# A change to a kernel

A Trainium2 kernel in raw Bass. Each change is traced through the code before it is run; then its result is given, and at the end why.

## The inputs

From the reference program:

~~~python
D_MODEL = 1024
BATCH = 1
SEQ = 256
DEPTH = 4
N_MIXERS = 3
EPS = 1e-6
SB_HEAD_DIM = 64
SB_HEADS = D_MODEL // SB_HEAD_DIM
Q_BLOCK = 128
CHUNK = 128
SG_WIDTH = D_MODEL
SG_GROUPS = 8
SG_HEAD_DIM = SG_WIDTH // SG_GROUPS
SSM_GROUP = 16
SSM_GROUPS = D_MODEL // SSM_GROUP
SSM_STATE = 64
DT_MIN = 1e-3
DT_MAX = 1e-1
D_FF = 2816
CONV_K = 3
N_A = (DEPTH + 2) // 3
N_B = (DEPTH + 1) // 3
N_C = DEPTH // 3
DEPTH_2 = 1
HEAD_DIM = 64
ROPE_DIM = HEAD_DIM // 4
ROPE_THETA = 500000.0
NORM_EPS = 1e-6
ATTN_SCALE = HEAD_DIM ** -0.5
NSA_HEADS = 8
NSA_GROUPS = 2
NSA_REP = NSA_HEADS // NSA_GROUPS
CMP_LEN = 32
CMP_STRIDE = 16
CMP_HIDDEN = 256
SEL_BLOCK = 64
SEL_TOPN = 8
WINDOW = 512
WIN_QBLOCK = 128
NSA_QCHUNK = 64
MOBA_HEADS = 8
MOBA_BLOCK = 256
MOBA_TOPK = 3
MOBA_QCHUNK = 16
PAD_MULT = 256
D_FF_2 = ((-(-8 * D_MODEL // 3)) + 255) // 256 * 256
PLE_DIM = 256
IN_COLS = sum(IN_SPLITS)
IN_CUTS = tuple(int(c) for c in np.cumsum(IN_SPLITS)[:-1])
def setup_inputs(seed=0):
    out = dict(first_inputs(seed))
    for name, value in second_inputs(seed + 1).items():
        if name != "x":
            out[name + "_2"] = value
    return out
def setup_inputs(seed=0):
    import zlib
    import numpy as np
    out = dict(_drawn_inputs(seed))
    spreads = {}
    factors = {'sg_norm_g': 2.926,
     'ssm_lam_re': 8.0,
     'ssm_log_dt': 2.749,
     'ssm_b_re': 3.601,
     'ssm_b_im': 3.583,
     'ssm_c_re': 3.63,
     'ssm_c_im': 3.501,
     'ffn_conv_b': 4.392,
     'nsa_q_gain_2': 6.33,
     'nsa_kc_gain_2': 8.0,
     'nsa_ks_gain_2': 8.0,
     'nsa_kw_gain_2': 8.0,
     'nsa_pe_k_2': 8.0,
     'nsa_pe_v_2': 3.957,
     'moba_q_gain_2': 6.347,
     'moba_k_gain_2': 7.138,
     'g_ple_2': 3.645}
    for name, (base, spread) in spreads.items():
        noise = np.random.default_rng([zlib.crc32(name.encode()), seed]).standard_normal(out[name].shape)
        drawn = base * np.exp(spread * noise) if base else spread * noise
        out[name] = __import__('jax').numpy.asarray(drawn.astype(out[name].dtype))
    for name, factor in factors.items():
        out[name] = (out[name] * factor).astype(out[name].dtype)
    return out
~~~

## The kernel

This version passes the check below. Parts that the changes do not touch are left out, as marked.

~~~python
from contextlib import ExitStack
import numpy as np
import concourse.bass as bass
from concourse import mybir
ALU = mybir.AluOpType
ACT_F = mybir.ActivationFunctionType
AX = mybir.AxisListType
F32 = mybir.dt.float32
F32R = mybir.dt.float32r
I32 = mybir.dt.int32
P = 128
T = 256
# ... lines 13 to 18 left out
NRAW = 4
NHL = 3
# ... lines 21 to 57 left out
class Signals:
    def __init__(self):
        self.handle, self.count, self.value, self.final = {}, {}, {}, False
    def up(self, name, *key, by=1):
        of = SEMAPHORE.get(name, name)
        n = self.count.get(of, 0) + by
        self.count[of] = n
        assert self.value.get((name, key), n if self.final else None) == (n if self.final else None), (name, key)
        self.value[name, key] = n
        return self.handle.get(of), by
    def on(self, name, *key):
        return SEMAPHORE.get(name, name), self.value[name, key] if self.final else 0
    def settle(self, handles):
        self.handle, self.count, self.final = handles, {}, True
class Nop:
    def then_inc(self, sem, by):
        return self
# ... lines 75 to 78 left out
    def wait_ge(self, name, value):
        if self.e is not None and self.seen.get(name, 0) < value:
            self.seen[name] = value
            self.e.wait_ge(self.sig.handle[name], value)
# ... lines 83 to 86 left out
    def activation(self, *a, **k):
        return NOP if self.e is None else self.e.activation(*a, **k)
    def preload_act_table_set(self, *a, **k):
        return NOP if self.e is None else self.e.preload_act_table_set(*a, **k)
    def tensor_tensor(self, *a, **k):
        return NOP if self.e is None else self.e.tensor_tensor(*a, **k)
# ... lines 93 to 112 left out
    def dma_start(self, *a, **k):
        return NOP if self.e is None else self.e.dma_start(*a, **k)
# ... lines 115 to 126 left out
def weight_plan(A):
    plan = []
    def tile(key, src, k, n):
        plan.append((key, src, k, n))
# ... lines 131 to 142 left out
        up, dn = (A["ffn_w_up"][l], A["ffn_w_down"][l]) if l < 4 else (A["w_ffn_in_2"][0], A["w_ffn_out_2"][0])
# ... lines 144 to 146 left out
                    tile(("up", l, s, blk), rows(up, 0, 8, s * DFF + blk * 256, s * DFF + (blk + 1) * 256), 8, 256)
# ... lines 148 to 181 left out
    def ple():
        tile(("pp",), rows(A["w_ple_proj_2"][0], 0, 2, 0, D), 2, D)
        for c in range(4):
            tile(("pg", c), rows(A["w_ple_gate_2"][0], 0, 8, c * 256, (c + 1) * 256), 8, 256)
    stick("stick0", 0), ffn(0), gating(), ffn(1), s5(), ffn(2), stick("stick1", 1), ffn(3), second(), ffn(4), ple()
# ... lines 187 to 189 left out
class Net:
    def __init__(self, nc, A, out, stack):
        self.nc, self.A, self.out = nc, A, out
        self.sig = Signals()
        self.up, self.on = self.sig.up, self.sig.on
        def sb(name, shape, dt=F32):
            return stack.enter_context(nc.sbuf_tensor(name, shape, dt))
        self.raw = [sb(f"raw{i}", [P, 2048]) for i in range(NRAW)]
        self.whi = [sb(f"whi{i}", [P, 2048], F32R) for i in range(NHL)]
        self.wlo = [sb(f"wlo{i}", [P, 2048], F32R) for i in range(NHL)]
        self.x = sb("xres", [P, 2, D])
        self.xh = sb("xh", [P, KT, T], F32R)
        self.xl = sb("xl", [P, KT, T], F32R)
        self.oh = sb("oh", [P, KT, T], F32R)
        self.ol = sb("ol", [P, KT, T], F32R)
        self.ar = sb("arena", [P, 10240])
        self.ar2 = sb("arena2", [P, 9216])
        self.ident = sb("ident", [P, P])
        self.ntri = sb("ntri", [P, P])
        self.nones = sb("nones", [P, P])
        self.gt = sb("gt", [P, 112])
        self.cv = sb("cv", [P, 704])
        self.sm = sb("sm", [P, 640])
        self.p2 = sb("p2", [P, 512])
        self.hpi = sb("hpi", [P, 1])
        self.mhalf = sb("mhalf", [P, 64])
        self.B = [stack.enter_context(nc.psum_tensor(f"ps{i}", [P, 512], F32)) for i in range(8)]
        self.tabs = nc.dram_tensor("tabs", [8, P, 2048], F32, kind="Internal").ap()
        self.tabv = self.tabs.rearrange("j p (q c t) -> j p q c t", q=4, c=2)
        self.smalls, self.sm_used = {}, 0
        self.plan = weight_plan(A)
        self.index = {key: i for i, (key, _, _, _) in enumerate(self.plan)}
        self.jk = carve(self.ar, 8192, 2, D)
        self.cst = carve(self.ar2, 8192, 7, P)
        self.wsS = carve(self.ar2, 7168, 8, P)
        self.wsT = carve(self.ar2, 6144, 8, P)
    def small(self, name, n):
        if name not in self.smalls:
            self.smalls[name] = self.sm[:, self.sm_used:self.sm_used + n]
            self.sm_used += n
            assert self.sm_used <= 640
        return self.smalls[name]
    def gcol(self, i):
        return self.gt[:, i:i + 1]
    def loads(self, sp):
        for i, (key, src, k, n) in enumerate(self.plan):
# ... lines 236 to 242 stand in the diff
        last = min(self.index[key] + ahead, len(self.plan) - 1)
# ... lines 244 to 249 stand in the diff
            ac.activation(self.whi[i % NHL][:, 0:k * n], self.raw[i % NRAW][:, 0:k * n], ACT_F.Copy).then_inc(*self.up("hi", i))
            self.hi_done += 1
    def cut_lo(self, dv, key, ahead=NHL - 1):
        last = min(self.index[key] + ahead, len(self.plan) - 1)
        while self.lo_done <= last:
# ... lines 255 to 260 stand in the diff
            self.lo_done += 1
    def tile(self, pe, *key):
        i = self.index[key]
# ... lines 264 to 270 stand in the diff
        pe.matmul(o, ah, bh, start=first, stop=False)
        pe.matmul(o, ah, bl, start=False, stop=False)
        return pe.matmul(o, al, bh, start=False, stop=last)
    def feat_major(self, pe, w, m, nk, o, ah, al, k0=0, xl_of=None, ol_of=None):
# ... lines 275 to 280 stand in the diff
                           k == 0, k == nk - 1)
        return ins
    def tok_major(self, pe, w, nk, k0, nK, ah, al, outs, n, xl_of=None):
        if xl_of is not None:
            pe.wait_ge(*self.on("xl", xl_of, k0 + nk - 1))
        for k in range(nk):
            for t in range(2):
                for j in range(len(outs[t])):
                    ts = slice(t * P, (t + 1) * P)
                    ins = self.mm3(pe, outs[t][j], ah[:, k0 + k, ts], al[:, k0 + k, ts], w[0][:, k, j * n:(j + 1) * n],
                                   w[1][:, k, j * n:(j + 1) * n], k0 + k == 0, k0 + k == nK - 1)
        return ins
    def into_residual(self, pe, w, k0, key, st, first, final):
        outs = [[self.B[4 + 2 * t + j][:, :] for j in range(2)] for t in range(2)]
        hi, lo = (self.xh, self.xl) if st == "second" else (self.oh, self.ol)
        def part(k, t, j):
            return self.mm3(pe, outs[t][j], hi[:, k0 + k, t * P:(t + 1) * P], lo[:, k0 + k, t * P:(t + 1) * P],
                            w[0][:, k, j * 512:(j + 1) * 512], w[1][:, k, j * 512:(j + 1) * 512], first and k == 0, final and k == 1)
        if final:
            for t in range(2):
                for j in range(2):
                    part(0, t, j)
                    ins = part(1, t, j)
                    if (t, j) != (1, 1):
                        ins.then_inc(*self.up("sum", st, t, j))
            ins.then_inc(*self.up("tile", *key))
            return
        for k in range(2):
            for t in range(2):
                for j in range(2):
                    ins = part(k, t, j)
        ins.then_inc(*self.up("tile", *key))
    def add_residual(self, dv, st, nxt, key):
        for t in range(2):
            for j in range(2):
                xs, b = self.x[:, t, j * 512:(j + 1) * 512], self.B[4 + 2 * t + j]
                if (t, j) == (1, 1):
                    self.rstd(dv, nxt, 0)
                    dv.wait_ge(*self.on("tile", *key))
                    dv.tensor_tensor(xs[:, 0:256], b[:, 0:256], xs[:, 0:256], ALU.add).then_inc(*self.up("x_half", nxt))
                    dv.tensor_tensor(xs[:, 256:512], b[:, 256:512], xs[:, 256:512], ALU.add).then_inc(*self.up("x_new", nxt, 1, 1))
                else:
                    dv.wait_ge(*self.on("sum", st, t, j))
                    dv.tensor_tensor(xs, b[:, :], xs, ALU.add).then_inc(*self.up("x_new", nxt, t, j))
# ... lines 325 to 349 left out
    def setup_sp(self, sp):
        xin = self.A["x"].rearrange("b (t p) d -> p (b t) d", p=P)
        for j in range(2):
            for t in range(2):
                c = slice(j * 512, (j + 1) * 512)
                sp.dma_start(self.x[:, t, c], xin[:, t, c]).then_inc(*self.up(f"x_in{t}{j}", by=16))
        pst = self.ar[:, 0:P]
        sp.dma_start(pst[0:64, :], self.A["norm_g"].rearrange("a b (k p) -> (a b k) p", p=P)).then_inc(*self.up("gains_in", by=16))
# ... lines 358 to 361 left out
    def gains_dve(self, dv):
        dv.wait_ge(*self.on("gains_turned"))
        dv.tensor_copy(self.gt[:, 0:64], self.B[0][:, 0:64]).then_inc(*self.up("gains"))
    NORM_BANKS = {"stick0": (4, 5, 0, 1, 2, 3, 6, 7), "stick1": (4, 5, 0, 1, 2, 3, 6, 7), "s5": (4, 5, 0, 1, 2, 3, 6, 7),
                  "ffn2": (0, 1, 4, 5, 6, 7, 2, 3), "ple": (4, 5, 6, 7)}
# ... lines 367 to 378 left out
    def wait_x(self, e, st, t, j, half=False):
        if st == "stick0":
# ... lines 381 to 385 left out
    def norm_act(self, ac, st, gcol, more=None):
        ss = self.small("ss" + st, 5)
        for t in range(2):
            for j in range(2):
                last = t == j == 1
                c = slice(j * 512, 768 if last else (j + 1) * 512)
# ... lines 392 to 400 left out
    def turned_act(self, ac, st, gcol):
# ... lines 402 to 405 left out
        for kt in range(KT):
            b, c = self.turned_at(st, kt)
            ac.wait_ge(*self.on("x_turned", st, kt // n))
            ac.activation(self.xh[:, kt, :], b[:, c:c + 256], ACT_F.Copy, scale=self.gcol(gcol + kt)).then_inc(*self.up("xh", st, kt))
    def rstd_dve(self, dv, st, t):
# ... lines 411 to 424 left out
        if st == "stick0":
            dv.wait_ge(*self.on("const", "ident"))
        dv.tensor_scalar(dg[:, t, :], self.ident[:, :], rs[:, t:t + 1], 32.0, ALU.mult, ALU.mult).then_inc(*self.up("scaled", st, t))
    def rstd_pool(self, po, st):
        rs = self.small("rs" + st, 6)
        for t in range(2):
            po.wait_ge(*self.on("part", st, t))
            if st == "stick0":
                po.wait_ge(*self.on("const", "mhalf"))
            po.tensor_tensor(rs[:, t:t + 1], rs[:, 2 + t:3 + t], self.mhalf[:, 0:1], ALU.pow).then_inc(*self.up("rstd", st, t))
    def turned_dve(self, dv, st, gcol):
        n = KT // len(self.norm_banks(st))
        for kt in range(KT):
            b, c = self.turned_at(st, kt)
            dv.wait_ge(*self.on("xh", st, n * (kt // n) + n - 1))
            dv.scalar_tensor_tensor(self.xl[:, kt, :], b[:, c:c + 256], self.gcol(gcol + kt), self.xh[:, kt, :].bitcast(F32),
                                    ALU.mult, ALU.subtract).then_inc(*self.up("xl", st, kt))
    def norm_pe(self, pe, st):
        banks, dg = self.norm_banks(st), self.diag(st)
        n = KT // len(banks)
        if st == "stick0":
            self.gains_pe(pe)
            pe.wait_ge(*self.on("gains"))
        for t in range(2):
            pe.wait_ge(*self.on("scaled", st, t))
            for kt in range(KT):
                b, c = self.turned_at(st, kt)
                read = self.bank_read(st, banks[kt // n]) if st != "stick0" and t == 0 else None
# ... lines 453 to 468 left out
    def ffn_pe(self, pe, l, hook=None):
        st = f"ffn{l}"
        for blk in range(NB + 2):
            if blk < NB:
                for s in range(2):
                    w = self.tile(pe, "up", l, s, blk)
# ... lines 475 to 478 left out
                    for m in range(2):
                        ins = self.feat_major(pe, w, m, 8, self.up_bank(blk, s)[:, m, :], self.xh, self.xl,
                                              xl_of=st if blk == s == m == 0 else None)
# ... lines 482 to 489 left out
    def ffn_act(self, ac, l, hook=None):
        for blk in range(NB + 2):
            if blk < NB:
                self.cut_hi(ac, ("up", l, 0, blk))
            if 1 <= blk <= NB:
# ... lines 495 to 507 left out
                ac.activation(self.oh[:, 2 * i:2 * i + 2, :], self.prod_buf(b), ACT_F.Copy).then_inc(*self.up("oh_ffn", l, b))
# ... lines 509 to 525 left out
    def ffn_dve(self, dv, l, nxt, hook=None):
        st = f"ffn{l}"
        for blk in range(NB + 2):
            if blk < NB:
                self.cut_lo(dv, ("up", l, 0, blk))
            if 1 <= blk <= NB:
# ... lines 532 to 541 left out
                dv.tensor_tensor(self.ol[:, 2 * i:2 * i + 2, :], p, self.oh[:, 2 * i:2 * i + 2, :].bitcast(F32),
                                 ALU.subtract).then_inc(*self.up("ol_ffn", l, b))
            if blk < NB:
                self.cut_lo(dv, ("up", l, 1, blk))
            if hook:
                hook(blk)
            if blk < NB and l < 4:
                c = self.conv_buf(blk)
                for sh in (1, 2):
                    for s in range(2):
                        dv.wait_ge(*(self.on("tap2", l, blk, s) if sh == 1 else self.on("tap1", l, blk, s)))
                        for m in range(2):
                            dst = c[:, 2 * s + m, sh:]
                            ins = dv.scalar_tensor_tensor(dst, self.up_bank(blk, s)[:, m, 0:256 - sh], self.conv_col(l, blk, 2 - sh, s, m), dst,
                                                          ALU.mult, ALU.add)
                        ins.then_inc(*self.up("tap1" if sh == 1 else "up_out", l, blk, s))
            if blk >= 2:
                self.cut_lo(dv, ("dn", l, blk - 2), 2 if blk < NB + 1 else 1)
# ... lines 560 to 566 left out
    def stick_pe(self, pe, st, early=None):
        qT, kT, v, (m_, _, w_) = self.stick_bufs()
        B, O = self.B, self.B[3]
        def qk(s, c):
# ... lines 571 to 573 left out
            for m in range(2):
                ins = self.feat_major(pe, w, m, 8, B[4 + c][:, m * 256:(m + 1) * 256], self.xh, self.xl,
                                      xl_of=st if s == c == m == 0 else None)
            ins.then_inc(*self.up("tile", "qk", st, s, c))
        def vals(blk, s):
# ... lines 579 to 584 left out
            ins = self.tok_major(pe, w, 4, 4 * s, 8, self.xh, self.xl, [[B[6][:, :]], [B[7][:, :]]], 512)
            ins.then_inc(*self.up("tile", "v", st, blk, s))
        def scores(h):
            r, i, z = slice(64 * (h % 2), 64 * (h % 2) + 64), h // 2, B[h % 3]
# ... lines 589 to 601 left out
        def values(h):
            r, w = slice(64 * (h % 2), 64 * (h % 2) + 64), w_[h % 3]
# ... lines 604 to 630 left out
    def stick_act(self, ac, st, early=None):
        qT, kT, v, (_, ln_, w_) = self.stick_bufs()
        B, O = self.B, self.B[3]
        def qk(s, c):
# ... lines 635 to 637 left out
            if c == 0:
                ac.activation(qT[:, 2 * s:2 * s + 2, :], bv, ACT_F.Copy, scale=0.125).then_inc(*self.up("qk_out", st, s, c))
            else:
                ac.activation(kT[:, 2 * s:2 * s + 2, :], bv, ACT_F.Copy).then_inc(*self.up("qk_out", st, s, c))
        qk(0, 0)
        qk(0, 1)
        for n in range(20):
# ... lines 645 to 650 left out
            if n >= 4 and n % 2:
                h = n - 4
                ac.wait_ge(*self.on("values", st, h))
                ac.activation(self.oh[:, h // 2, :], O[:, 0:256], ACT_F.Copy).then_inc(*self.up("oh", st, h // 2))
# ... lines 655 to 662 left out
            if n in self.V_FILL:
                blk, s = self.V_FILL[n]
                self.cut_hi(ac, ("v", st, blk, s))
                if s == 1:
                    ac.wait_ge(*self.on("tile", "v", st, blk, 1))
                    ac.activation(v[:, 0, blk * 512:(blk + 1) * 512], B[6][:, :], ACT_F.Copy).then_inc(*self.up("v_act", st, blk))
# ... lines 669 to 671 left out
    def stick_dve(self, dv, st, nxt, early=None):
        qT, kT, v, (m_, ln_, _) = self.stick_bufs()
        B, O = self.B, self.B[3]
        self.cut_lo(dv, ("qk", st, 0, 0))
        self.cut_lo(dv, ("qk", st, 0, 1))
        for n in range(20):
            if n >= 4 and n % 2:
                i = (n - 4) // 2
                dv.wait_ge(*self.on("oh", st, i))
                dv.tensor_tensor(self.ol[:, i, :], O[:, 0:256], self.oh[:, i, :].bitcast(F32), ALU.subtract).then_inc(*self.up("ol", st, i))
# ... lines 682 to 691 left out
            if n in self.QK_FILL:
                self.cut_lo(dv, ("qk", st) + self.QK_FILL[n])
            if n in self.V_FILL:
                blk, s = self.V_FILL[n]
                self.cut_lo(dv, ("v", st, blk, s))
# ... lines 697 to 699 left out
            if n in self.PROJ_FILL:
                self.cut_lo(dv, ("proj", st, self.PROJ_FILL[n]))
            if early:
                early(n)
        self.cut_lo(dv, ("proj", st, 3), 1)
# ... lines 705 to 719 left out
    def conv_rows_pool(self, po):
# ... lines 721 to 723 left out
        po.dma_start(cst[:, 0:4, :], cw[0:512, :].rearrange("(a r) p -> r a p", r=P)).then_inc(*self.up("cv_in0", by=16))
        po.dma_start(cst[0:16, 4, :], cw[512:528, :]).then_inc(*self.up("cv_in1", by=16))
        po.dma_start(cst[16:128, 4, :], cb[0:112, :]).then_inc(*self.up("cv_in2", by=16))
        po.dma_start(cst[0:64, 5, :], cb[112:176, :]).then_inc(*self.up("cv_in3", by=16))
        for i, name in enumerate(("g_mix_2", "g_ffn_2", "g_ple_2", "sg_norm_g", "ssm_d")):
            po.dma_start(cst[8 * i:8 * i + 8, 6, :], A[name].rearrange("a (k p) -> (a k) p", p=P)).then_inc(*self.up(f"g_in{i}", by=16))
        po.dma_start(cst[40:48, 6, :], A["final_norm_g"].rearrange("(k p) -> k p", p=P)).then_inc(*self.up("g_in5", by=16))
    def early_pool(self, po):
        def at(n):
            if n == 2:
                self.conv_rows_pool(po)
                po.dma_start(self.wsS, self.A["sg_w_s"][0].rearrange("g t s -> t g s")).then_inc(*self.up("ws_in", by=16))
# ... lines 736 to 740 left out
    def early_pe(self, pe):
        B, cst = self.B, self.cst
        def at(n):
            if n == 7:
                pe.wait_ge(*self.on("v_act", "stick0", 0))
                pe.wait_ge(*self.on("v_dve", "stick0", 0))
# ... lines 747 to 755 left out
            if n == 10:
                pe.wait_ge(*self.on("ws_masked"))
                pe.wait_ge(*self.on("qk_out", "stick0", 3, 1))
# ... lines 759 to 782 left out
    def bias_rows(self, sp):
        _, _, bB, _, _ = self.gating_bufs()
        sp.wait_ge(*self.on("tile", "proj", "stick0", 3))
        sp.dma_start(bB.rearrange("p a b -> p (a b)"),
                     self.A["sg_b"].rearrange("a g t -> (a g t)").partition_broadcast(P)).then_inc(*self.up("bias_in", by=16))
    def gating_pe(self, pe):
        _, vg, _, _, _ = self.gating_bufs()
        B = self.B
        for blk in range(2):
            for s in range(2):
                w = self.tile(pe, "gv", blk, s)
                ins = self.tok_major(pe, w, 4, 4 * s, 8, self.xh, self.xl, [[B[2 * blk][:, :]], [B[2 * blk + 1][:, :]]], 512,
                                     xl_of="gate" if blk == 0 else None)
                ins.then_inc(*self.up("tile", "gv", blk, s))
        for s in range(4):
# ... lines 798 to 800 left out
            for m in range(2):
                ins = self.feat_major(pe, w, m, 8, B[4 + s % 3][:, m * 256:(m + 1) * 256], self.xh, self.xl)
# ... lines 803 to 814 left out
    def gating_act(self, ac):
# ... lines 816 to 830 left out
        for g in range(8):
            ac.wait_ge(*self.on("sg_prod", g))
            ac.activation(self.oh[:, g, :], gb[g % 3], ACT_F.Copy).then_inc(*self.up("oh", "gate", g))
# ... lines 834 to 840 left out
    def gating_dve(self, dv, nxt):
        uT, vg, bB, jk, gb = self.gating_bufs()
        ss, rs = self.small("ssg", 2), self.small("rsg", 2)
        for blk in range(2):
            for s in range(2):
                self.cut_lo(dv, ("gv", blk, s))
# ... lines 847 to 851 left out
        for s in range(4):
            self.cut_lo(dv, ("gu", s))
# ... lines 854 to 857 left out
        for g in range(8):
# ... lines 859 to 870 left out
            dv.tensor_tensor(self.ol[:, g, :], gbuf, self.oh[:, g, :].bitcast(F32), ALU.subtract).then_inc(*self.up("ol", "gate", g))
            if g in (3, 5, 7):
                self.cut_lo(dv, ("proj", "gate", (g - 3) // 2))
        self.cut_lo(dv, ("proj", "gate", 3), 1)
# ... lines 875 to 886 left out
    def s5_params_pool(self, po):
        k = self.s5_views()
        row, A = k["row"], self.A
        po.dma_start(row[0], A["ssm_lam_re"].rearrange("a (q g) p -> (a q) (g p)", g=2)).then_inc(*self.up("lam0", by=16))
        po.dma_start(row[1], A["ssm_lam_im"].rearrange("a (q g) p -> (a q) (g p)", g=2)).then_inc(*self.up("lam1", by=16))
        po.dma_start(row[3][:, 0:2], A["ssm_log_dt"].rearrange("a (q g) -> (a q) g", g=2)).then_inc(*self.up("lam2", by=16))
# ... lines 893 to 901 left out
        def exp(o, z, which):
# ... lines 903 to 905 left out
            ts(t1, t1, MAGIC, None, ALU.subtract)
# ... lines 907 to 928 left out
        ts(t1, t1, MAGIC, None, ALU.subtract)
# ... lines 930 to 941 left out
        for o, u, v_, op in ((k["cre"], ar, ai, ALU.add), (k["cim"], ai, ar, ALU.subtract)):
# ... lines 943 to 947 left out
        for l in range(7):
            tt(sq, p2[:, l, :, :], p2[:, l, :, :], ALU.mult)
            tt(t1, p2[:, l, 0, :], p2[:, l, 1, :], ALU.mult)
            tt(p2[:, l + 1, 0, :], sq[:, 0, :], sq[:, 1, :], ALU.subtract)
            ts(p2[:, l + 1, 1, :], t1, 2.0, None, ALU.mult)
    def s5_tables_pool(self, po, js):
        p2 = self.s5_views()["p2"]
        m1, m2 = carve(self.ar2, 7168, 4, 2, P), carve(self.ar2, 8192, 4, 2, P)
        for j in js:
# ... lines 957 to 963 left out
            for l in range(8):
# ... lines 965 to 973 left out
                po.tensor_tensor(tb[:, :, 0, n:2 * n], u1[:, :, 0, :], u2[:, :, 1, :], ALU.subtract)
                po.tensor_tensor(tb[:, :, 1, n:2 * n], u1[:, :, 1, :], u2[:, :, 0, :], ALU.add).then_inc(*self.up("s5_table", j, l))
            po.wait_ge(*self.on("s5_table", j, 7))
            po.dma_start(self.tabv[j], tb).then_inc(*self.up(f"tab_out{j}", by=16))
# ... lines 978 to 983 left out
    def s5_io_pool(self, po):
# ... lines 985 to 989 left out
        po.dma_start(br, A["ssm_b_re"][0].rearrange("(q g) p h -> (g p) q h", g=2)).then_inc(*self.up("b_in0", by=16))
        po.dma_start(bi, A["ssm_b_im"][0].rearrange("(q g) p h -> (g p) q h", g=2)).then_inc(*self.up("b_in1", by=16))
        po.iota(self.small("s5i", 2).bitcast(I32)[:, 0:1], [[0, 1]], base=0, channel_multiplier=1).then_inc(*self.up("s5_iota"))
        po.wait_ge(*self.on("s5_bbar"))
        po.dma_start(cr, A["ssm_c_re"][0].rearrange("(j a) h p -> (a h) j p", a=8)).then_inc(*self.up("c_in0", by=16))
        po.dma_start(ci, A["ssm_c_im"][0].rearrange("(j a) h p -> (a h) j p", a=8)).then_inc(*self.up("c_in1", by=16))
    def s5_prep_pe(self, pe, l):
# ... lines 997 to 1005 left out
        def at1(blk):
            if blk in (9, 10, 11, 12):
# ... lines 1008 to 1012 left out
                for hf in range(2):
                    for jj in range(4):
                        j = 4 * hf + jj
                        if blk < 11:
                            src = ob[blk - 9][:, 4 * j:4 * j + 4, :, :].rearrange("p q g h -> p (q g h)")
                        else:
                            src = cm[blk - 11][:, j, :, :].rearrange("p g s -> p (g s)")
                        ins = pe.transpose(self.B[2 * ((blk + 1) % 2) + hf][:, jj * P:(jj + 1) * P], src, self.ident[:, :])
# ... lines 1021 to 1033 left out
    def s5_prep_dve(self, dv, l):
# ... lines 1035 to 1053 left out
        def at1(blk):
            if blk == 7:
# ... lines 1056 to 1058 left out
                for i, (u, v_, op) in enumerate(((br, bi, ALU.subtract), (bi, br, ALU.add))):
# ... lines 1060 to 1064 left out
                    for g in range(2):
                        r = slice(64 * g, 64 * g + 64)
# ... lines 1067 to 1081 left out
            if blk in (9, 10, 11, 12):
                for hf in range(2):
                    bv = self.B[2 * ((blk + 1) % 2) + hf][:, :].rearrange("p (a b) -> p a b", b=P)
                    o = slice(4 * hf, 4 * hf + 4)
# ... lines 1086 to 1104 left out
    def s5_pe(self, pe):
# ... lines 1106 to 1108 left out
        def u_slot(s):
# ... lines 1110 to 1112 left out
            for m in range(2):
                ins = self.feat_major(pe, w, m, 8, B[4 + s % 2][:, m * 256:(m + 1) * 256], self.xh, self.xl, xl_of="s5" if s + m == 0 else None)
            ins.then_inc(*self.up("tile", "su", s))
        def drive(n):
            j, qq = divmod(n, 4)
            b, r = B[qq % 2], slice(32 * qq, 32 * qq + 32)
# ... lines 1119 to 1124 left out
        def read_out(n):
            j, qq = divmod(n, 4)
            cs_ = slice(32 * qq, 32 * qq + 32)
# ... lines 1128 to 1139 left out
        def glu(hf, c, s):
# ... lines 1141 to 1145 left out
            for t in range(2):
                for k in range(4):
                    kk, tt_ = 4 * s + k, slice(t * P, (t + 1) * P)
# ... lines 1149 to 1167 left out
    def s5_act(self, ac):
        uT, rings, tabs = self.s5_bufs()
        B = self.B
        def load_tab(j):
# ... lines 1172 to 1176 left out
            ac.dma_start(tabs[j % 2], self.tabv[j]).then_inc(*self.up(f"tab_in{j % 2}", j, by=16))
        def u_slot(s):
            self.cut_hi(ac, ("su", s))
            ac.wait_ge(*self.on("tile", "su", s))
            ac.activation(uT[:, 2 * s:2 * s + 2, :], B[4 + s % 2][:, :].rearrange("p (a b) -> p a b", b=256),
                          ACT_F.Copy).then_inc(*self.up("u_out", s))
# ... lines 1183 to 1185 left out
        for n in range(36):
# ... lines 1187 to 1190 left out
            if n >= 4 and n % 4 == 3:
# ... lines 1192 to 1196 left out
                ac.activation(self.oh[:, j, :], y, ACT_F.Copy).then_inc(*self.up("oh", "s5", j))
# ... lines 1198 to 1209 left out
    def s5_pool(self, po):
        _, R, tabs = self.s5_bufs()
        for n in range(34):
# ... lines 1213 to 1224 left out
            if n < 32:
# ... lines 1226 to 1229 left out
                po.tensor_tensor(zi[:, 1, :], t1[:, 1, :], t2[:, 0, :], ALU.subtract).then_inc(*self.up("zi", n))
    def s5_dve(self, dv, nxt):
        uT, R, tabs = self.s5_bufs()
        mag, B = self.s5_views()["mag"], self.B
        self.cut_lo(dv, ("su", 0))
        for n in range(36):
            if n in (1, 2, 3):
                self.cut_lo(dv, ("su", n))
# ... lines 1238 to 1270 left out
            if n >= 4 and n % 4 == 3:
# ... lines 1272 to 1278 left out
                dv.tensor_tensor(self.ol[:, j, :], y, self.oh[:, j, :].bitcast(F32), ALU.subtract).then_inc(*self.up("ol", "s5", j))
            if n in (22, 26):
                self.cut_lo(dv, ("glu", 0, (n - 22) // 4, 0))
            if n == 33:
                self.cut_lo(dv, ("glu", 1, 0, 0))
        self.cut_lo(dv, ("glu", 1, 1, 0))
        for hf in range(2):
            self.cut_lo(dv, ("glu", hf, 1, 1))
            self.cut_lo(dv, ("glu", hf, 0, 1), 2 - hf)
# ... lines 1288 to 1312 left out
    def nsa_prep_pool(self, po):
# ... lines 1314 to 1341 left out
        for i, n in enumerate([g[0] for g in GAINS] + ["nsa_kc_gain_2"]):
            po.dma_start(GG[:, i, :], A[n].rearrange("a d -> (a d)").partition_broadcast(P)).then_inc(*self.up(f"gg_in{i}", by=16))
        for i, n in enumerate(("nsa_ck_w2_2", "nsa_cv_w2_2")):
            po.dma_start(v["W2"][:, i, :, :], A[n][0].rearrange("(k p) n -> p k n", p=P)).then_inc(*self.up(f"w2_in{i}", by=16))
        for i, n in enumerate(("nsa_pe_k_2", "nsa_pe_v_2")):
            po.dma_start(v["PST"][0:16, i, :], A[n][0].rearrange("(a l) d -> a (l d)", l=2)).then_inc(*self.up(f"pe_in{i}", by=16))
        po.dma_start(v["PS"], A["p_2"].rearrange("a b (t p) d -> p (a b t) d", p=P)).then_inc(*self.up("p_in", by=16))
        po.dma_start(v["FG"], A["final_norm_g"].partition_broadcast(P)).then_inc(*self.up("fg_in", by=16))
        pos = A["positions_2"]
        po.wait_ge(*self.on("pos_zero"))
        po.dma_start(v["pi"][:, 0:2], pos.rearrange("b (t p) -> p (b t)", p=P), allow_slow_non_contiguous=True).then_inc(*self.up("pos_in0", by=16))
        po.dma_start(v["pi"][0:15, 2:3], pos[:, 31:T:16].rearrange("b c -> c b"), allow_slow_non_contiguous=True).then_inc(*self.up("pos_in1", by=16))
# ... lines 1354 to 1375 left out
    def nsa_prep_dve(self, dv):
        v = self.nsa_views()
        def at(blk):
# ... lines 1379 to 1383 left out
            if blk == 7:
# ... lines 1385 to 1395 left out
                dv.tensor_scalar(t1, t1, MAGIC, None, ALU.subtract).then_inc(*self.up("nsa_turn", 2))
# ... lines 1397 to 1409 left out
    def final_rstd_dve(self, dv, t):
# ... lines 1411 to 1415 left out
        for o, lo, hi, j in parts:
            dv.wait_ge(*self.on("squared", st, t, j))
            dv.tensor_tensor_reduce(self.fn_junk(o), self.jk[:, t, lo:hi], v["FG2"][:, lo:hi], 1.0, 0.0, ALU.mult, ALU.add,
# ... lines 1419 to 1454 left out
    def final_norm_dve(self, dv):
        v, rs = self.nsa_views(), self.small("rsf", 12)
        self.turned_dve(dv, "second", 104)
# ... lines 1458 to 1487 left out
    def second_pe(self, pe):
        N, V, B = self.nsa_views(), self.mix_views(), self.B
        QK, QT, VV = V["QK"], V["QT"], V["VV"]
        def block(name, n=512):
            bk = self.BLOCK_BANKS[name]
            nk = 4 if n == 512 else 8
            for s in range(8 // nk):
# ... lines 1495 to 1501 left out
                ins = self.tok_major(pe, w, nk, nk * s, 8, self.xh, self.xl, [[B[bk[t]][:, 0:n]] for t in range(2)], n)
# ... lines 1503 to 1515 left out
        for m in range(2):
            ins = self.feat_major(pe, w, m, 8, B[0][:, m * 256:(m + 1) * 256], self.xh, self.xl, xl_of="second" if m == 0 else None)
# ... lines 1518 to 1565 left out
    def y_turn_pe(self, pe, V, p, bank):
        src = V["OA"].rearrange("p t h d -> p t (h d)")
# ... lines 1568 to 1578 left out
        for k in range(2):
            for t in range(2):
                kt = 2 * p + k
                ins = pe.transpose(self.B[bank][:, k * 256 + t * P:k * 256 + (t + 1) * P], src[:, t, kt * P:(kt + 1) * P], self.ident[:, :])
        ins.then_inc(*self.up("y_turned", p))
    def y_turn_act(self, ac, p, bank):
        ac.wait_ge(*self.on("y_turned", p))
        ac.activation(self.oh[:, 2 * p:2 * p + 2, :], self.B[bank][:, :].rearrange("p (a b) -> p a b", b=256),
                      ACT_F.Copy).then_inc(*self.up("oh", "y", p))
    def y_turn_dve(self, dv, p, bank):
        dv.wait_ge(*self.on("oh", "y", p))
        dv.tensor_tensor(self.ol[:, 2 * p:2 * p + 2, :], self.B[bank][:, :].rearrange("p (a b) -> p a b", b=256),
                         self.oh[:, 2 * p:2 * p + 2, :].bitcast(F32), ALU.subtract).then_inc(*self.up("ol", "y", p))
    def attend_pe(self, pe, N, V):
        B, QT, VV, side = self.B, V["QT"], V["VV"], self.B[7]
        def front(n):
            qi, ki, base, _, _, _ = self.UNITS[n]
            r, b = slice(64 * base, 64 * base + 64), B[n % 2]
# ... lines 1597 to 1639 left out
        def c_scores():
# ... lines 1641 to 1643 left out
            for g in range(2):
                r_ = slice(64 * g, 64 * g + 64)
# ... lines 1646 to 1664 left out
        for n in range(28):
            if n < 24:
                front(n)
            if n < 16:
# ... lines 1669 to 1672 left out
                ins = self.feat_major(pe, w, m, 8, B[6][:, m * 256:(m + 1) * 256], self.xh, self.xl)
# ... lines 1674 to 1693 left out
    def second_act(self, ac):
# ... lines 1695 to 1715 left out
        def qt(p):
            ac.wait_ge(*self.on("qt_turned", p))
            ac.activation(V["QT"][:, 2 * p:2 * p + 2, :], B[self.QT_OUT[p][1]][:, :].rearrange("p (a b) -> p a b", b=256),
                          ACT_F.Copy).then_inc(*self.up("qt_act", p))
        self.cut_hi(ac, ("kc",))
        ac.wait_ge(*self.on("tile", "kc"))
        ac.activation(V["kcv"], B[0][:, :].rearrange("p (a b) -> p a b", b=256), ACT_F.Copy).then_inc(*self.up("kcv"))
# ... lines 1723 to 1726 left out
        ac.activation(V["fh"][:, 0:960], self.ar2[:, 4608:5568], ACT_F.Copy).then_inc(*self.up("fh_cut"))
# ... lines 1728 to 1731 left out
        for t in range(2):
            ac.activation(V["VV"][:, t, 4:12, :], B[6 + t][:, :].rearrange("p (h d) -> p h d", d=64), ACT_F.Copy).then_inc(*self.up("vv_m", t))
# ... lines 1734 to 1757 left out
        for i in range(4):
            self.cut_hi(ac, ("mup", i))
            if i % 2:
                for s in range(2):
                    s2 = 2 * (i // 2) + s
                    ac.wait_ge(*self.on("gate_sum", s2))
                    ac.activation(self.xh[:, 2 * s2:2 * s2 + 2, :], V["GZ"][0][s2], ACT_F.Copy).then_inc(*self.up("oh", "second", s2))
# ... lines 1765 to 1768 left out
    def attend_act(self, ac, N, V):
        side = self.B[7]
        for n in range(28):
            if n < 24:
                p_, sv = V["PB"][n % 3], V["sv"][n % 6]
                ac.wait_ge(*self.on("a_nmax", n))
                for i, (lo, hi) in enumerate(((0, P), (P, 384))):
                    ins = ac.activation(p_[:, lo:hi], p_[:, lo:hi], ACT_F.Exp, scale=SCALE, bias=sv[:, i:i + 1], accum_out=sv[:, 2 + i:3 + i])
                ins.then_inc(*self.up("a_exp", n))
            if n < 16:
# ... lines 1779 to 1781 left out
                else:
                    ac.wait_ge(*self.on("tile", "gz", i))
                    ac.activation(V["GZ"][i // 4][i % 4], self.B[6][:, :].rearrange("p (a b) -> p a b", b=256),
                                  ACT_F.Copy).then_inc(*self.up("gz_out", i))
            if 2 <= n < 26 and n % 2:
# ... lines 1787 to 1790 left out
                ac.activation(V["PTB"][h % 3], self.B[2 + h % 2][:, 0:384], ACT_F.Copy).then_inc(*self.up("a_pt_act", h))
# ... lines 1792 to 1798 left out
            if n == 7:
                ac.wait_ge(*self.on("c_turned"))
                ac.activation(V["PC"], side[:, 0:256].rearrange("p (a b) -> p a b", b=P), ACT_F.Copy).then_inc(*self.up("c_pc"))
            if n in (13, 14):
                self.y_turn_act(ac, n - 11, 7)
    def rope(self, e, t1, t2, c, s, u, name, out):
# ... lines 1805 to 1809 left out
        e.tensor_tensor(t1, u[0], u[1], ALU.subtract)
# ... lines 1811 to 1838 left out
    def second_dve(self, dv, nxt):
        N, V, B = self.nsa_views(), self.mix_views(), self.B
        QK, GG = V["QK"], N["GG"]
        def cuts(name):
            for s in range(2):
                self.cut_lo(dv, (name, s))
        def heads(name, h0, n, t, gi):
            b = B[self.BLOCK_BANKS[name][t]][:, :]
            dst = QK[:, t, h0:h0 + n, :]
            sq = V["SQ"][self.SQ_USE[name, t] % 3][:, 0:n, :]
            dv.wait_ge(*self.on("head_sq", name, t))
            if name == "qn":
                ins = dv.tensor_tensor(dst.rearrange("p (r g) d -> p r g d", g=2), b.rearrange("p (g r d) -> p r g d", g=2, r=4),
                                       GG[:, gi:gi + 1, :].unsqueeze(1).to_broadcast([P, 4, 2, 64]), ALU.mult)
            elif name == "kvn":
                src = b.rearrange("p (a k h d) -> p a k h d", a=2, k=2, h=2)[:, :, 0, :, :]
                dst = dst.rearrange("p (a h) d -> p a h d", h=2)
                for i in range(2):
                    ins = dv.tensor_tensor(dst[:, i, :, :], src[:, i, :, :], GG[:, gi + i:gi + i + 1, :].to_broadcast([P, 2, 64]), ALU.mult)
            else:
                ins = dv.tensor_tensor(dst, b.rearrange("p (h d) -> p h d", d=64), GG[:, gi:gi + 1, :].to_broadcast([P, n, 64]), ALU.mult)
# ... lines 1860 to 1868 left out
        self.cut_lo(dv, ("kc",))
# ... lines 1870 to 1888 left out
        dv.tensor_tensor(V["fl"][:, 0:960], self.ar2[:, 4608:5568], V["fh"][:, 0:960].bitcast(F32), ALU.subtract).then_inc(*self.up("fl_cut"))
# ... lines 1890 to 1905 left out
        self.cut_lo(dv, ("mix",))
# ... lines 1907 to 1911 left out
        for c in range(2):
            for i in range(2):
                self.cut_lo(dv, ("cmp", c, i))
# ... lines 1915 to 1919 left out
        for i in range(4):
            br = 1 - i % 2
            self.cut_lo(dv, ("mup", i))
            for s in range(2):
# ... lines 1924 to 1928 left out
                if br == 0:
# ... lines 1930 to 1932 left out
                    dv.tensor_tensor(self.xl[:, 2 * s2:2 * s2 + 2, :], gz, self.xh[:, 2 * s2:2 * s2 + 2, :].bitcast(F32),
                                     ALU.subtract).then_inc(*self.up("ol", "second", s2))
            if i == 2:
                self.cut_lo(dv, ("proj", "second", 0))
        for i in range(1, 4):
            self.cut_lo(dv, ("proj", "second", i), 2 if i < 3 else 1)
        self.add_residual(dv, "second", nxt, ("proj", "second", 3))
    def attend_dve(self, dv, N, V):
# ... lines 1941 to 1950 left out
        for n in range(28):
            if n < 24:
# ... lines 1953 to 1956 left out
                for i, (lo, hi) in enumerate(((0, P), (P, 384))):
                    ins = dv.tensor_tensor_reduce(p_[:, lo:hi], b[:, lo:hi], cmf[:, lo:hi], 1.0, -3.0e38, ALU.add, ALU.max, sv[:, i:i + 1])
# ... lines 1959 to 1961 left out
            if n < 16 and n % 2 == 0:
                self.cut_lo(dv, ("gz", n // 2))
# ... lines 1964 to 2018 left out
            if n == 5:
# ... lines 2020 to 2026 left out
                dv.tensor_tensor(sc16, sc16, mx.unsqueeze(2).to_broadcast([P, 16, 16]), ALU.subtract).then_inc(*self.up("sc_top"))
# ... lines 2028 to 2032 left out
                r2 = rcp.rearrange("p (t h) -> p t h", t=2)
                step(dv.tensor_tensor(r2, r2, V["gt4"][:, :, :, 0], ALU.mult), 9)
                dv.tensor_tensor(sc16, sc16, rcp.unsqueeze(2).to_broadcast([P, 16, 16]), ALU.mult).then_inc(*self.up("c_prob"))
            if n in (8, 9):
                t = n - 8
                dv.wait_ge(*self.on("c_out", t))
                dv.tensor_copy(OA[:, t, 0:8, :], side[:, :].rearrange("p (a b) -> p a b", b=64)).then_inc(*self.up("cmp_out", t))
            if n in (13, 14):
                self.y_turn_dve(dv, n - 11, 7)
    def ple_bufs(self):
        return carve(self.ar, 512, 2, D), carve(self.ar, 2560, 2, D)
    def p_turn_pe(self, pe):
        ps, b = self.nsa_views()["PS"], self.B[2]
        def at(blk):
            if blk == 2:
                pe.wait_ge(*self.on("gated", 4, 1))
                pe.wait_ge(*self.on("silu", 4, 1))
                pe.wait_ge(*self.on("p_in"))
                for kk in range(2):
                    for t in range(2):
                        ins = pe.transpose(b[:, kk * 256 + t * P:kk * 256 + (t + 1) * P], ps[:, t, kk * P:(kk + 1) * P], self.ident[:, :])
                ins.then_inc(*self.up("p_turned"))
        return at
    def p_turn_act(self, ac):
        def at(blk):
            if blk == 2:
                ac.wait_ge(*self.on("p_turned"))
                ac.activation(self.oh[:, 6:8, :], self.B[2][:, :].rearrange("p (a b) -> p a b", b=256), ACT_F.Copy).then_inc(*self.up("oh", "p"))
        return at
    def p_turn_dve(self, dv):
        def at(blk):
            if blk == 2:
                dv.wait_ge(*self.on("oh", "p"))
                dv.tensor_tensor(self.ol[:, 6:8, :], self.B[2][:, :].rearrange("p (a b) -> p a b", b=256), self.oh[:, 6:8, :].bitcast(F32),
                                 ALU.subtract).then_inc(*self.up("prep_out", 4, 2))
        return at
    def ple_pe(self, pe):
        B = self.B
        w = self.tile(pe, "pp")
        outs = [[B[2 * t + j][:, :] for j in range(2)] for t in range(2)]
        self.tok_major(pe, w, 2, 0, 2, self.oh[:, 6:8, :], self.ol[:, 6:8, :], outs, 512).then_inc(*self.up("tile", "pp"))
        self.norm_pe(pe, "ple")
        for c in range(4):
# ... lines 2076 to 2082 stand in the diff
    def ple_act(self, ac):
        pj, sg = self.ple_bufs()
        B = self.B
        self.cut_hi(ac, ("pp",))
        self.norm_act(ac, "ple", 80)
        ac.wait_ge(*self.on("tile", "pp"))
        for t in range(2):
            for j in range(2):
                ac.activation(pj[:, t, j * 512:(j + 1) * 512], B[2 * t + j][:, :], ACT_F.Copy).then_inc(*self.up("pj", t, j))
        for c in range(4):
            self.cut_hi(ac, ("pg", c))
            ac.wait_ge(*self.on("tile", "pg", c))
            for t in range(2):
# ... lines 2096 to 2103 stand in the diff
            cc = slice(c * 256, (c + 1) * 256)
            for t in range(2):
                dv.wait_ge(*self.on("pg_sig", c, t))
                dv.tensor_tensor(sg[:, t, cc], sg[:, t, cc], pj[:, t, cc], ALU.mult).then_inc(*self.up("pg_prod", c, t))
                dv.wait_ge(*self.on("pg_prod", c, t))
                dv.tensor_tensor(self.x[:, t, cc], self.x[:, t, cc], sg[:, t, cc], ALU.add).then_inc(*self.up("x_out", c, t))
    def stores(self, sp):
        dst = self.out.rearrange("b (t p) d -> p (b t) d", p=P)
        for c in range(4):
            cc = slice(c * 256, (c + 1) * 256)
            for t in range(2):
                sp.wait_ge(*self.on("x_out", c, t))
                sp.dma_start(dst[:, t, cc], self.x[:, t, cc]).then_inc(*self.up("stored", c, t, by=16))
        sp.wait_ge(*self.on("stored", 3, 1))
    def sync(self, sp):
        self.setup_sp(sp)
        self.loads(sp)
        self.stores(sp)
    def gpsimd(self, po):
        self.setup_pool(po)
        self.rstd_pool(po, "stick0")
        self.stick_pool(po, "stick0", self.early_pool(po))
        self.rstd_pool(po, "ffn0")
        self.s5_params_pool(po)
        self.s5_tables_pool(po, range(0, 2))
        self.rstd_pool(po, "gate")
        self.gating_pool(po)
        self.s5_tables_pool(po, range(2, 3))
        self.rstd_pool(po, "ffn1")
        self.s5_tables_pool(po, range(3, 8))
        self.s5_io_pool(po)
        self.rstd_pool(po, "s5")
        self.s5_pool(po)
        self.rstd_pool(po, "ffn2")
        self.rstd_pool(po, "stick1")
        self.stick_pool(po, "stick1")
        self.rstd_pool(po, "ffn3")
        self.nsa_prep_pool(po)
        self.final_rstd_pool(po)
        self.second_pool(po)
        self.rstd_pool(po, "ffn4")
        self.rstd_pool(po, "ple")
    def scalar(self, ac):
        self.hi_done = 0
        ac.preload_act_table_set("natural_log_exp_and_others")
        self.norm_act(ac, "stick0", 0, more=lambda: self.cut_hi(ac, ("qk", "stick0", 0, 0), 0))
        self.stick_act(ac, "stick0")
        self.norm_act(ac, "ffn0", 8)
        self.ffn_act(ac, 0, self.s5_prep_act(ac))
        self.norm_act(ac, "gate", 16)
        self.gating_act(ac)
        self.norm_act(ac, "ffn1", 24)
        self.ffn_act(ac, 1)
        self.norm_act(ac, "s5", 32)
        self.s5_act(ac)
        self.norm_act(ac, "ffn2", 40)
        self.ffn_act(ac, 2)
        ac.preload_act_table_set("natural_log_exp_and_others")
        self.norm_act(ac, "stick1", 48)
        self.stick_act(ac, "stick1")
        self.norm_act(ac, "ffn3", 56)
        self.ffn_act(ac, 3, self.nsa_prep_act(ac))
        self.norm_act(ac, "second", 104, more=lambda: ac.wait_ge(*self.on("nsa_rot")))
        self.second_act(ac)
        self.norm_act(ac, "ffn4", 72)
        self.ffn_act(ac, 4, self.p_turn_act(ac))
        self.ple_act(ac)
# ... lines 2171 to 2178 stand in the diff
        self.turned_dve(dv, "ffn0", 8)
        self.ffn_dve(dv, 0, "gate", self.s5_prep_dve(dv, 0))
        self.turned_dve(dv, "gate", 16)
        self.gating_dve(dv, "ffn1")
        self.turned_dve(dv, "ffn1", 24)
        self.ffn_dve(dv, 1, "s5", self.s5_prep_dve(dv, 1))
        self.turned_dve(dv, "s5", 32)
        self.s5_dve(dv, "ffn2")
        self.turned_dve(dv, "ffn2", 40)
        self.ffn_dve(dv, 2, "stick1")
        self.turned_dve(dv, "stick1", 48)
        self.stick_dve(dv, "stick1", "ffn3")
        self.turned_dve(dv, "ffn3", 56)
        self.ffn_dve(dv, 3, "second", self.nsa_prep_dve(dv))
        self.final_norm_dve(dv)
        self.second_dve(dv, "ffn4")
        self.turned_dve(dv, "ffn4", 72)
        self.ffn_dve(dv, 4, "ple", self.p_turn_dve(dv))
        self.ple_dve(dv)
    def tensor(self, pe):
        self.tiles_used = 0
        self.norm_pe(pe, "stick0")
        self.stick_pe(pe, "stick0", self.early_pe(pe))
        self.norm_pe(pe, "ffn0")
        self.ffn_pe(pe, 0, self.s5_prep_pe(pe, 0))
        self.norm_pe(pe, "gate")
        self.gating_pe(pe)
        self.norm_pe(pe, "ffn1")
        self.ffn_pe(pe, 1, self.s5_prep_pe(pe, 1))
        self.norm_pe(pe, "s5")
        self.s5_pe(pe)
        self.norm_pe(pe, "ffn2")
        self.ffn_pe(pe, 2)
        self.norm_pe(pe, "stick1")
        self.stick_pe(pe, "stick1")
        self.norm_pe(pe, "ffn3")
        self.ffn_pe(pe, 3, self.nsa_prep_pe(pe))
        self.norm_pe(pe, "second")
        self.second_pe(pe)
        self.norm_pe(pe, "ffn4")
        self.ffn_pe(pe, 4, self.p_turn_pe(pe))
        self.ple_pe(pe)
PREP_BANKS = {(0, 3): 2, (1, 10): 9, (3, 5): 4, (4, 3): 2}
def program(nc, A, out):
# ... lines 2223 to 2256 left out
~~~

## The check

Each version is built for the chip and then run in the instruction-level simulator with its race detector on. The run must end, and the outputs must be finite and agree with the reference within bounds. A version can fail by a data race, a semaphore race, a deadlock, NaN or inf, wrong values, a read of memory that it has not written, or a refusal by the build. The simulator fills memory that was never written with NaN and refuses most reads of bytes that still belong to an earlier tile.

## Change 1, to the kernel above

~~~diff
--- before.py
+++ after.py
@@ -236,7 +236,11 @@
             if i >= NRAW:
                 sp.wait_ge(*self.on("lo", i - NRAW))
             dst = self.raw[i % NRAW][:, 0:k * n].rearrange("p (k n) -> p k n", k=k)
-            sp.dma_start(dst, src).then_inc(*self.up(f"raw{i % NRAW}", i, by=16))
+            if i == 0:
+                sp.dma_start(dst[:, 0:4, :], src[:, 0:4, :]).then_inc(*self.up("raw_first", by=16))
+                sp.dma_start(dst[:, 4:8, :], src[:, 4:8, :]).then_inc(*self.up("raw0", 0, by=16))
+            else:
+                sp.dma_start(dst, src).then_inc(*self.up(f"raw{i % NRAW}", i, by=16))
             if key == ("gv", 1, 1):
                 self.bias_rows(sp)
     def cut_hi(self, ac, key, ahead=NHL - 1):
@@ -244,6 +248,13 @@
         while self.hi_done <= last:
             i = self.hi_done
             _, _, k, n = self.plan[i]
+            if i == 0:
+                ac.wait_ge(*self.on("raw_first"))
+                ac.activation(self.whi[0][:, 0:1024], self.raw[0][:, 0:1024], ACT_F.Copy).then_inc(*self.up("hi_first"))
+                ac.wait_ge(*self.on("raw0", 0))
+                ac.activation(self.whi[0][:, 1024:2048], self.raw[0][:, 1024:2048], ACT_F.Copy).then_inc(*self.up("hi", 0))
+                self.hi_done = 1
+                continue
             ac.wait_ge(*self.on(f"raw{i % NRAW}", i))
             if i >= NHL:
                 ac.wait_ge(*self.on("tile", *self.plan[i - NHL][0]))
@@ -255,6 +266,11 @@
             i = self.lo_done
             _, _, k, n = self.plan[i]
             s = slice(0, k * n)
+            if i == 0:
+                dv.wait_ge(*self.on("hi_first"))
+                dv.tensor_tensor(self.wlo[0][:, 0:1024], self.raw[0][:, 0:1024], self.whi[0][:, 0:1024].bitcast(F32),
+                                 ALU.subtract).then_inc(*self.up("lo_first"))
+                s = slice(1024, 2048)
             dv.wait_ge(*self.on("hi", i))
             dv.tensor_tensor(self.wlo[i % NHL][:, s], self.raw[i % NRAW][:, s], self.whi[i % NHL][:, s].bitcast(F32),
                              ALU.subtract).then_inc(*self.up("lo", i))
@@ -264,7 +280,7 @@
         assert i == self.tiles_used, (key, self.plan[self.tiles_used][0])
         self.tiles_used += 1
         _, _, k, n = self.plan[i]
-        pe.wait_ge(*self.on("lo", i))
+        pe.wait_ge(*(self.on("lo", i) if i else self.on("lo_first")))
         return (self.whi[i % NHL][:, 0:k * n].rearrange("p (k n) -> p k n", k=k),
                 self.wlo[i % NHL][:, 0:k * n].rearrange("p (k n) -> p k n", k=k))
     def mm3(self, pe, o, ah, al, bh, bl, first, last):
@@ -275,6 +291,8 @@
         for k in range(nk):
             if xl_of is not None:
                 pe.wait_ge(*self.on("xl", xl_of, k0 + k))
+                if xl_of == "stick0" and k == 4:
+                    pe.wait_ge(*self.on("lo", 0))
             if ol_of is not None:
                 pe.wait_ge(*self.on("ol", ol_of, k0 + k))
             ins = self.mm3(pe, o, w[0][:, k, m * P:(m + 1) * P], w[1][:, k, m * P:(m + 1) * P], ah[:, k0 + k, :], al[:, k0 + k, :],
@@ -2076,7 +2094,7 @@
             w = self.tile(pe, "pg", c)
             for t in range(2):
                 for k in range(8):
-                    pe.wait_ge(*self.on("xl", "ple", 7))
+                    pe.wait_ge(*self.on("xl", "ple", 7 if t else k))
                     ins = self.mm3(pe, B[4 + c][:, t * 256:(t + 1) * 256], self.xh[:, k, t * P:(t + 1) * P], self.xl[:, k, t * P:(t + 1) * P],
                                    w[0][:, k, :], w[1][:, k, :], k == 0, k == 7)
             ins.then_inc(*self.up("tile", "pg", c))
@@ -2096,8 +2114,9 @@
                 ac.activation(sg[:, t, c * 256:(c + 1) * 256], B[4 + c][:, t * 256:(t + 1) * 256], ACT_F.Sigmoid).then_inc(*self.up("pg_sig", c, t))
     def ple_dve(self, dv):
         pj, sg = self.ple_bufs()
+        self.cut_lo(dv, ("pp",), 1)
+        self.turned_dve(dv, "ple", 80)
         self.cut_lo(dv, ("pp",))
-        self.turned_dve(dv, "ple", 80)
         dv.wait_ge(*self.on("pj", 1, 1))
         for c in range(4):
             self.cut_lo(dv, ("pg", c))
@@ -2171,8 +2190,8 @@
     def vector(self, dv):
         self.lo_done = 0
         self.rstd_dve(dv, "stick0", 0)
+        self.gains_dve(dv)
         self.rstd_dve(dv, "stick0", 1)
-        self.gains_dve(dv)
         self.cut_lo(dv, ("qk", "stick0", 0, 0), 0)
         self.turned_dve(dv, "stick0", 0)
         self.stick_dve(dv, "stick0", "ffn0", self.early_dve(dv))
~~~

### Trace

**1. Hunks in order.**
- `loads`: tile 0 arrives in two DMAs, k 0:4 on `raw_first` and k 4:8 on `raw0`, both into raw[0].
- `cut_hi`: tile 0 is copied to whi[0] as 0:1024 (`hi_first`) and 1024:2048 (`hi`, 0).
- `cut_lo`: wlo[0] is written in the same halves (`lo_first`, then `lo`, 0).
- `tile`: for i = 0 the PE waits on `lo_first`.
- `feat_major`: for "stick0" at k == 4 it adds a wait on `lo`, 0.
- `ple_pe`: t = 0 waits on xl k, and t = 1 on xl 7. Banks 4 to 7.
- `ple_dve`: `cut_lo(("pp",), 1)` comes before `turned_dve`, and the full `cut_lo` after it.
- `vector`: `gains_dve` moves between the two `rstd_dve` calls. It reads bank 0 and writes gt.

**2. Split load.** In raw[0], viewed as k = 8, n = 256, k 0:4 is columns 0:1024 and k 4:8 is 1024:2048. The plan begins with `stick("stick0", 0)`, and the first cut asked for is ("qk","stick0",0,0), which the PE uses with nk = 8. Can one DMA's increments satisfy the other's wait? The names differ, and `SEMAPHORE.get(name, name)` gives each its own semaphore unless the table, left out, maps them together. `raw0` still reaches 16 for i = 0, so tile 4's value is unchanged. The added DMA starts nothing that reads the other half.

**3. ACT and DVE halves.** ACT waits `raw_first` and writes whi[0][:, 0:1024]. It then waits `raw0` = 16, writes 1024:2048 and raises `hi` to 1. `self.hi_done = 1; continue` leads to tile 1, so no tile is cut twice. DVE waits `hi_first` and writes wlo[0][:, 0:1024]. It then sets s = 1024:2048, waits `hi` = 1 and raises `lo` to 1. All four operands are 1024 wide in SBUF, with the dtypes of the old instruction. Can tile 4's DMA overwrite raw[0] during the first subtract? SP waits `lo` = 1, raised by the later subtract. The Trainium skill's page on TensorE calls ACT and DVE strict FIFO, and its VectorE page has a DRAIN after each op, so the first subtract has drained before the second begins.

**4. PE use of tile 0.** `tile` returns after `lo_first`, which follows `hi_first`. The first call is s = c = m = 0 with `xl_of=st`. k = 0..3 reads columns below 1024. At k = 4 the PE waits `lo` >= 1, so k = 4..7 has both halves. The m = 1 call has no `xl_of`, but it follows m = 0 on the same queue, after that wait. "stick1" has index far above 0 and takes the plain `lo` wait. No element is read before it is written.

**5. `gains_dve` moved.** Could this form a circle? DVE finishes `rstd_dve(0)` and waits `gains_turned`. The PE runs `gains_pe` first in `norm_pe("stick0")`, before any `scaled` wait, so the printed order has no PE dependence on `rstd_dve(1)`. The body of `gains_pe` is left out. Bank 0 is protected as before: the PE waits `gains` before its first norm transpose. DVE's later read of gt comes after gains → x_turned → xh. No cycle appears.

**6. Moved cuts in `ple_dve`.** From lo_done at pg 0, `ahead=1` leaves lo_done past pg 0; pg 1 may be cut after the norm. The PE's `norm_pe("ple")` does not need pg 1, and ACT's `cut_hi(("pp",))` already covers pp, pg 0 and pg 1. The last pg index clamps in `min(..., len(plan) - 1)`. No deadlock. A consequence for step 7 is that `lo` for pg 0 has been raised before `turned_dve` starts, so `tile(pe, "pg", 0)` need not delay the PE until the norm ends.

**7. `ple_pe` against `turned_dve`.** `NORM_BANKS["ple"]` is (4, 5, 6, 7). With KT = 8, n = 8 // 4 = 2. `norm_pe` uses `banks[kt // n]`, so kt 0 and 1 are in bank 4, 2 and 3 in bank 5, 4 and 5 in bank 6, and 6 and 7 in bank 7. Each kt is 256 fp32 columns, so bank 4 is full with two halves.

DVE for kt = 0 waits xh 1, reads one half of bank 4 and raises xl 0. DVE for kt = 1 has the same xh wait, already met, so it follows at once, reading the other half of bank 4 on all 128 partitions.

PE at c = 0, t = 0, k = 0 now waits `xl` "ple" 0 only. Its `mm3` writes `B[4][:, 0:256]` with start = True. The next wait, xl 1, comes at k = 1, after the three matmuls of k = 0 have been issued.

Are the bytes disjoint? `turned_at` is left out, but with columns 0:256 for kt = 0 and 256:512 for kt = 1, the t = 0 output covers only the half already read, and the `7 if t` wait guards the other. That closes byte overlap, not bank sharing. The Trainium skill's PSUM page says two engines on one bank and 32-partition quadrant at once raise a collision even at disjoint columns, and that ordering must be by bank × quadrant. Here both engines use all four quadrants of bank 4.

Does any other line order DVE's kt = 1 read before this write? The old wait on xl 7 did, and it is now absent for t = 0, k = 0. `tile` waits `lo` of pg 0, which precedes `turned_dve` (step 6). `tok_major` for "pp" and `norm_pe` are earlier PE work. ACT's part in bank 4 ends with xh 1, which says nothing of DVE. Nothing closes it.

**8. Whether the pair is close in time.** xl 0 releases the PE at the moment DVE's next instruction, a 256-element PSUM read, becomes free to run. `turned_dve` itself waits for all xh of a bank (`n * (kt // n) + n - 1`) before reading any of it, so ACT and DVE never share one; this code orders access by bank. In the 8-bank norms n = 1, and per-k waits leave no second half unread.

**9. Remaining trips.** At k = 1 the PE waits xl 1, and bank 4 is then fully read. Middle k = 4 touches bank 4 only as a write. c = 1 to 3 write banks 5 to 7 after t = 1 of c = 0 has waited xl 7, so these are ordered. Values would be right if the accesses did not collide.

**10. Weighing.** The split of tile 0 holds on the printed lines, as does the moved gains copy. The one unclosed place is the PE's k = 0 write into bank 4 against DVE's kt = 1 read. It has no ordering on any schedule and is likely to overlap. The forecast is that the race detector reports a PSUM bank conflict in the ple gate. The remaining doubt is whether the detector judges only by bytes.

Verdict before the run: it fails with a data race (chance of passing: 14 in 100).

### Result

The version failed with a data race.

~~~text
PsumBankConflict: PSUM bank conflict (core 0): PE WRITE(ps4) and the earlier DVE READ(ps4) both use PSUM bank 4, partitions 0-31, and nothing orders them: the earlier instruction is DVE instruction #1651 and engine PE is only synchronized with DVE instructions through #1650.
Prior Instruction I-6685 : DVE TensorScalarPtr out=[dt.float32r@xl_set+256:[[2048, 128], [1, 256]]] in=[dt.float32@ps4_set+256:[[512, 128], [1, 256]], dt.float32@gt_set+81:[[112, 128], [1, 1]], dt.float32@xh_set+256:[[2048, 128], [1, 256]]] op0=AluOpType.mult reverse0=False op1=AluOpType.subtract reverse1=False apply_transpose=False is_tensor_scalar_addr=False is_scalar_tensor_tensor=True is_tensor_tensor_scan=False negate_second_output=False  update:S[xl]++1
Current Instruction I-18242 :  PE Matmult wait:S[xl]>=81 out=[dt.float32@ps4_set:[[512, 128], [1, 256]]] in=[dt.float32r@whi2_set:[[2048, 128], [1, 256]], dt.float32r@xh_set:[[2048, 128], [1, 128]]] start_tensor_calc=True stop_tensor_calc=False tile_size=(128, 128) tile_position=(0, 0) 
~~~

## Trying a fix

Step 7 found this fault: `S[xl]>=81` is the PE's wait for kt = 0 of "ple", and DVE #1651, reading `ps4_set+256` with gain column 81, is kt = 1. A repair must make the first write to bank 4 follow both reads, so at t = 0 the wait for k = 0 has to name xl 1 or a later one.

~~~diff
--- before.py
+++ after.py
@@ -2095,5 +2095,5 @@
             for t in range(2):
                 for k in range(8):
-                    pe.wait_ge(*self.on("xl", "ple", 7 if t else k))
+                    pe.wait_ge(*self.on("xl", "ple", 7 if t else max(k, 1)))
                     ins = self.mm3(pe, B[4 + c][:, t * 256:(t + 1) * 256], self.xh[:, k, t * P:(t + 1) * P], self.xl[:, k, t * P:(t + 1) * P],
                                    w[0][:, k, :], w[1][:, k, :], k == 0, k == 7)
~~~

For c = 0, t = 0, the PE now waits for xl 1 before its first write, so both DVE reads of bank 4 are over; later k keep their own waits, and banks 5 to 7 come after xl 7. The wait asks for an increment DVE raises without needing the gate, so no circle arises. The remaining risk is a second fault in the split of tile 0 or the moved cuts, though stick0 ran earlier in the program than this message. Chance of passing: 91 in 100.

The patched version passed the check.

The run confirms that the named order was the missing one: the bank conflict is gone and no second fault shows (the patched version was not run on a chip). The patch cures the fault. It gives up only the overlap of the k = 0 matmuls at c = 0, t = 0 with DVE's kt = 1 read; the later per-k waits stay. The printed lines show no other place to mend. The split of tile 0 and the moved cuts passed together, with no run testing each alone.

## Why change 1 failed

The rule that decides the case, in the message and in the Trainium skill's PSUM page, is that two engines on one bank and quadrant need an order even where their bytes are disjoint. Before the change, the wait on xl 7 at every k put all of DVE's norm reads before the first gate write. A chip would be harmed if the two overlap: the PSUM page gives PSUM_COLLISION and mostly wrong data for the reader (not run).

The trace in hindsight. The forecast was right. Step 7 decided it, down to the bank, the kt = 1 read and the k = 0 write. In step 10's "It has no ordering on any schedule and is likely to overlap", the missing order is confirmed; the likelihood is neither confirmed nor refuted, since the message reports only that nothing orders the two. Step 3 goes too far in "so the first subtract has drained before the second begins": the Trainium skill's VectorE page says that a next op that is not held starts earlier, and both subtracts start at partition 0 in every operand, so the second is not held by a change of quadrant. The split itself is unchanged in the patched version, which passed. Step 3's "All four operands" is also a miscount: each subtract has three, two inputs and one output. The result settles the doubt whether the detector judges only by bytes: it judges by bank and partitions. Step 7's column placement by `turned_at` rested on left-out lines, and the message's `ps4_set+256` confirms it for kt = 1. Step 5 rested on the unseen body of `gains_pe`, and step 2 on the unseen `SEMAPHORE` table.

To carry over. When a whole-stage wait is loosened to a per-tile wait before a matmul into a PSUM bank just being evacuated, check that the awaited tile is the last one read from that bank in the quadrants the matmul writes, not merely from the overwritten columns.
